# Store the second half of the tokens in reverse order, and rework the GLA level scores, masks and stick-breaking tables to match

A Trainium2 kernel in Tile, reviewed for correctness before it was run.

## The reference

~~~python
import jax, jax.numpy as jnp
from jax import lax
import numpy as np
D_MODEL = 2048
BATCH = 1
SEQ = 256
DEPTH = 2
CHUNK = 64
Q_BLOCK = 128
N_A_LAYERS = DEPTH // 2
N_B_LAYERS = DEPTH - N_A_LAYERS
EPS = 1e-6
GLA_HEADS = 4
GLA_QK_DIM = D_MODEL // 2
GLA_V_DIM = D_MODEL
GLA_DK = GLA_QK_DIM // GLA_HEADS
GLA_DV = GLA_V_DIM // GLA_HEADS
GLA_GATE_RANK = 16
GLA_GATE_TAU = 16.0
GLA_IN_DIM = 2 * GLA_QK_DIM + 2 * GLA_V_DIM + GLA_GATE_RANK
SB_HEADS = 16
SB_HEAD_DIM = D_MODEL // SB_HEADS
SB_KV_HEADS = 4
SB_GROUP = SB_HEADS // SB_KV_HEADS
SB_KV_DIM = SB_KV_HEADS * SB_HEAD_DIM
D_FF = 4 * D_MODEL
kernel_name = "yoco_gla_stickbreaking_hybrid"
def rms_norm(x, g):
    xf = x.astype(jnp.float32)
    y = xf * lax.rsqrt(jnp.mean(xf * xf, axis=-1, keepdims=True) + EPS)
    return (y * g.astype(jnp.float32)).astype(x.dtype)
def sq_relu_mlp(x, w_up, w_down):
    return jnp.square(jax.nn.relu(x @ w_up)) @ w_down
def _to_chunks(t, n_heads, d):
    b, s, _ = t.shape
    return t.reshape(b, s // CHUNK, CHUNK, n_heads, d).transpose(1, 0, 3, 2, 4)
def gla_mixer(x, w_in, w_gate_up, b_gate, g_head, w_out):
    b, s, _ = x.shape
    proj = x @ w_in
    i0 = GLA_QK_DIM
    i1 = 2 * GLA_QK_DIM
    i2 = i1 + GLA_V_DIM
    i3 = i2 + GLA_V_DIM
    q = proj[..., :i0].astype(jnp.float32) * (GLA_DK ** -0.5)
    k = proj[..., i0:i1].astype(jnp.float32)
    v = proj[..., i1:i2].astype(jnp.float32)
    r = proj[..., i2:i3]
    a_low = proj[..., i3:]
    log_alpha = jax.nn.log_sigmoid((a_low @ w_gate_up + b_gate).astype(jnp.float32)) / GLA_GATE_TAU
    qc = _to_chunks(q, GLA_HEADS, GLA_DK)
    kc = _to_chunks(k, GLA_HEADS, GLA_DK)
    vc = _to_chunks(v, GLA_HEADS, GLA_DV)
    gc = _to_chunks(log_alpha, GLA_HEADS, GLA_DK)
    causal = jnp.tril(jnp.ones((CHUNK, CHUNK), dtype=bool))
    def step(state, inp):
        q_i, k_i, v_i, g_i = inp
        cum = jnp.cumsum(g_i, axis=-2)
        o_inter = jnp.einsum('bhik,bhkv->bhiv', q_i * jnp.exp(cum), state)
        diff = cum[:, :, :, None, :] - cum[:, :, None, :, :]
        decay = jnp.exp(jnp.where(causal[:, :, None], diff, -jnp.inf))
        scores = jnp.einsum('bhik,bhjk,bhijk->bhij', q_i, k_i, decay)
        o_intra = jnp.einsum('bhij,bhjv->bhiv', scores, v_i)
        last = cum[:, :, -1:, :]
        new_state = (jnp.exp(last[:, :, 0, :])[..., None] * state
                     + jnp.einsum('bhjk,bhjv->bhkv', k_i * jnp.exp(last - cum), v_i))
        return new_state, o_inter + o_intra
    s0 = jnp.zeros((b, GLA_HEADS, GLA_DK, GLA_DV), jnp.float32)
    _, o = lax.scan(step, s0, (qc, kc, vc, gc))
    o = o.transpose(1, 0, 3, 2, 4).reshape(b, s, GLA_HEADS, GLA_DV).astype(x.dtype)
    o = rms_norm(o, g_head)
    o = o * jax.nn.silu(r.reshape(b, s, GLA_HEADS, GLA_DV))
    return o.reshape(b, s, GLA_V_DIM) @ w_out
def shared_kv(h, g, w_kv):
    b, s, _ = h.shape
    kv = rms_norm(h, g) @ w_kv
    k = kv[..., :SB_KV_DIM].reshape(b, s, SB_KV_HEADS, SB_HEAD_DIM).transpose(0, 2, 1, 3)
    v = kv[..., SB_KV_DIM:].reshape(b, s, SB_KV_HEADS, SB_HEAD_DIM).transpose(0, 2, 1, 3)
    return k, v
def stick_breaking_mixer(x, w_q, k_sh, v_sh, w_out):
    b, s, _ = x.shape
    n_blk = s // Q_BLOCK
    q = (x @ w_q).reshape(b, s, SB_KV_HEADS, SB_GROUP, SB_HEAD_DIM)
    q = q.reshape(b, n_blk, Q_BLOCK, SB_KV_HEADS, SB_GROUP, SB_HEAD_DIM).transpose(1, 0, 3, 4, 2, 5)
    key_pos = jnp.arange(s)
    scale = SB_HEAD_DIM ** -0.5
    def one_block(args):
        q_blk, blk = args
        q_pos = blk * Q_BLOCK + jnp.arange(Q_BLOCK)
        mask = key_pos[None, :] < q_pos[:, None]
        z = jnp.einsum('bngqd,bnsd->bngqs', q_blk, k_sh).astype(jnp.float32) * scale
        log_one_minus = jnp.where(mask, -jax.nn.softplus(z), 0.0)
        tail = lax.cumsum(log_one_minus, axis=4, reverse=True) - log_one_minus
        w = jnp.where(mask, jnp.exp(jax.nn.log_sigmoid(z) + tail), 0.0)
        return jnp.einsum('bngqs,bnsd->bngqd', w.astype(v_sh.dtype), v_sh)
    o = lax.map(one_block, (q, jnp.arange(n_blk)))
    o = o.transpose(1, 0, 4, 2, 3, 5).reshape(b, s, SB_HEADS * SB_HEAD_DIM)
    return o @ w_out
def setup_inputs(seed: int = 0) -> dict:
    key = jax.random.key(seed)
    ks = jax.random.split(key, 16)
    def nrm(k, shape, fan_in):
        return jax.random.normal(k, shape, jnp.float32) * (fan_in ** -0.5)
    def gain(k, shape):
        return 1.0 + 0.01 * jax.random.normal(k, shape, jnp.float32)
    return {
        "x": jax.random.normal(ks[0], (BATCH, SEQ, D_MODEL), jnp.float32),
        "norm1_g": gain(ks[1], (DEPTH, D_MODEL)),
        "norm2_g": gain(ks[2], (DEPTH, D_MODEL)),
        "gla_w_in": nrm(ks[3], (N_A_LAYERS, D_MODEL, GLA_IN_DIM), D_MODEL),
        "gla_w_gate_up": nrm(ks[4], (N_A_LAYERS, GLA_GATE_RANK, GLA_QK_DIM), GLA_GATE_RANK),
        "gla_b_gate": 0.1 * jax.random.normal(ks[5], (N_A_LAYERS, GLA_QK_DIM), jnp.float32),
        "gla_head_g": gain(ks[6], (N_A_LAYERS, GLA_DV)),
        "gla_w_out": nrm(ks[7], (N_A_LAYERS, GLA_V_DIM, D_MODEL), GLA_V_DIM),
        "kv_norm_g": gain(ks[8], (D_MODEL,)),
        "kv_w": nrm(ks[9], (D_MODEL, 2 * SB_KV_DIM), D_MODEL),
        "sb_w_q": nrm(ks[10], (N_B_LAYERS, D_MODEL, SB_HEADS * SB_HEAD_DIM), D_MODEL),
        "sb_w_out": nrm(ks[11], (N_B_LAYERS, SB_HEADS * SB_HEAD_DIM, D_MODEL), SB_HEADS * SB_HEAD_DIM),
        "mlp_w_up": nrm(ks[12], (DEPTH, D_MODEL, D_FF), D_MODEL),
        "mlp_w_down": nrm(ks[13], (DEPTH, D_FF, D_MODEL), D_FF),
        "final_g": gain(ks[14], (D_MODEL,)),
    }
def reference(x, norm1_g, norm2_g, gla_w_in, gla_w_gate_up, gla_b_gate, gla_head_g,
              gla_w_out, kv_norm_g, kv_w, sb_w_q, sb_w_out, mlp_w_up, mlp_w_down, final_g):
    h = x
    k_sh = None
    v_sh = None
    for layer in range(DEPTH):
        if layer < N_A_LAYERS:
            h = h + gla_mixer(rms_norm(h, norm1_g[layer]), gla_w_in[layer], gla_w_gate_up[layer],
                              gla_b_gate[layer], gla_head_g[layer], gla_w_out[layer])
        else:
            if layer == N_A_LAYERS:
                k_sh, v_sh = shared_kv(h, kv_norm_g, kv_w)
            j = layer - N_A_LAYERS
            h = h + stick_breaking_mixer(rms_norm(h, norm1_g[layer]), sb_w_q[j], k_sh, v_sh, sb_w_out[j])
        h = h + sq_relu_mlp(rms_norm(h, norm2_g[layer]), mlp_w_up[layer], mlp_w_down[layer])
    return rms_norm(h, final_g)
_first_inputs = setup_inputs
def setup_inputs(seed=0):
    import zlib
    import numpy as np
    out = dict(_first_inputs(seed))
    spreads = {}
    factors = {'norm1_g': 4.491, 'norm2_g': 5.073, 'gla_head_g': 8.0, 'kv_norm_g': 8.0, 'final_g': 5.561}
    for name, (base, spread) in spreads.items():
        noise = np.random.default_rng([zlib.crc32(name.encode()), seed]).standard_normal(out[name].shape)
        drawn = base * np.exp(spread * noise) if base else spread * noise
        out[name] = __import__('jax').numpy.asarray(drawn.astype(out[name].dtype))
    for name, factor in factors.items():
        out[name] = (out[name] * factor).astype(out[name].dtype)
    return out
_narrow_inputs = setup_inputs
def setup_inputs(seed=0):
    out = dict(_narrow_inputs(seed))
    wider = {'norm2_g': 4.46, 'gla_head_g': 4.25, 'kv_norm_g': 9.81, 'final_g': 6.28}
    for name, times in wider.items():
        mean = out[name].mean()
        out[name] = (mean + times * (out[name] - mean)).astype(out[name].dtype)
    return out
_drawn_inputs = setup_inputs
def setup_inputs(seed=0):
    import zlib
    import numpy as np
    out = dict(_drawn_inputs(seed))
    spreads = {}
    factors = {}
    for name, (base, spread) in spreads.items():
        noise = np.random.default_rng([zlib.crc32(name.encode()), seed]).standard_normal(out[name].shape)
        drawn = base * np.exp(spread * noise) if base else spread * noise
        out[name] = __import__('jax').numpy.asarray(drawn.astype(out[name].dtype))
    for name, factor in factors.items():
        out[name] = (out[name] * factor).astype(out[name].dtype)
    return out
~~~

## The kernel before

This version passed the check below.

~~~python
import math
from contextlib import ExitStack
import concourse.bass as bass
import concourse.tile as tile
from concourse import mybir
from concourse._compat import with_exitstack
F32 = mybir.dt.float32
F32R = mybir.dt.float32r
U8 = mybir.dt.uint8
U32 = mybir.dt.uint32
AF = mybir.ActivationFunctionType
ALU = mybir.AluOpType
AX = mybir.AxisListType
P = 128
D = 2048
KT = D // P
T = 256
NT = T // P
FF = 8192
NQ = FF // D
CH = 512
NCH = D // CH
EPS = 1e-6
GLA_H = 4
DK = 256
DV = 512
TAU = 16.0
LEVELS = (64, 32, 16, 8, 4, 2, 1)
KVH = 4
GRP = 4
HD = 128
@with_exitstack
def yoco_kernel(ctx: ExitStack, tc: tile.TileContext, a: dict):
    nc = tc.nc
    V, S, PE = nc.vector, nc.scalar, nc.tensor
    S.preload_act_table_set("natural_log_exp_and_others")
    const = ctx.enter_context(tc.tile_pool(name="const", bufs=1))
    actp = ctx.enter_context(tc.tile_pool(name="actp", bufs=1))
    wraw = ctx.enter_context(tc.tile_pool(name="wraw", bufs=3))
    wsp = [[ctx.enter_context(tc.tile_pool(name=f"ws{k}{n}", bufs=1)) for n in range(3)] for k in "hl"]
    tmp = ctx.enter_context(tc.tile_pool(name="tmp", bufs=11))
    half = ctx.enter_context(tc.tile_pool(name="half", bufs=4))
    stat = ctx.enter_context(tc.tile_pool(name="stat", bufs=3))
    actx = ctx.enter_context(tc.tile_pool(name="actx", bufs=1))
    psB = ctx.enter_context(tc.tile_pool(name="psB", bufs=2, space=bass.MemoryType.PSUM))
    psA = ctx.enter_context(tc.tile_pool(name="psA", bufs=4, space=bass.MemoryType.PSUM))
    psM = ctx.enter_context(tc.tile_pool(name="psM", bufs=2, space=bass.MemoryType.PSUM))
    def t512(name, dt=F32):
        return tmp.tile([P, 512], dt, tag="t512", name=name)
    def t256(name):
        return half.tile([P, T], F32, tag="t256", name=name)
    def psm(name):
        return psM.tile([P, 512], F32, tag="psM", name=name)
    def act_tile(name, pool=None):
        return (pool or actp).tile([P, KT, 2 * T], F32R, tag="act", name=name)
    def x_tile(name, skip):
        t = actx.tile([P, KT * 2 * T + 24], F32R, tag="act", name=name)
        return t[:, skip:skip + KT * 2 * T].rearrange("p (k t) -> p k t", k=KT)
    pending = []
    given = [0]
    def pump(n=1):
        for _ in range(n):
            while pending:
                try:
                    next(pending[0])
                    break
                except StopIteration:
                    pending.pop(0)
    def drain(n=None):
        while pending and (n is None or given[0] - len(pending) < n):
            pump()
    def give(gen):
        given[0] += 1
        pending.append(gen)
    def out_order(w):
        return [w[c, i] for c in (0, 1) for i in range(3)] + [w[c, 3] for c in (0, 1)] + \
            [w[c, i] for c in (2, 3) for i in range(4)]
    plan = []
    place = {}
    def plan_mlp(up, down):
        for q in range(NQ):
            unit_plan([up[q * KT + f] for f in range(KT)], X_AT)
            plan.extend(down[q, c, i] for c in range(NCH) for i in range(4))
    ROOM = 96
    BASE = [[120, 88, 56], [24, 120, 88]]
    X_AT, XG_AT, KV_AT = 32, 56, 120
    def unit_plan(units, at):
        for u in units:
            place[len(plan)] = at
            plan.append(u)
    def split_weights(i):
        two = []
        at = place.get(i // 2)
        for k, name in enumerate(("wh", "wl")):
            to = 120 if at is None else at - (16 if k == 0 else 0)
            skip = (to - BASE[k][i % 3]) % 128
            if skip > ROOM:
                skip -= 64
            two.append(wsp[k][i % 3].tile([P, 1024 + ROOM], F32R, tag="w", name=name)[:, skip:skip + 1024])
        return two
    for hd in range(GLA_H):
        qk = [a["w_q"][2 * hd], a["w_q"][2 * hd + 1], a["w_k"][2 * hd], a["w_k"][2 * hd + 1]]
        if hd == 0:
            plan += [w[hd, i] for i in range(4) for w in (a["w_v"], a["w_r"])]
            unit_plan(qk, XG_AT)
        else:
            unit_plan(qk, XG_AT)
            plan += [w[hd, i] for w in (a["w_v"], a["w_r"]) for i in range(4)]
    plan += out_order(a["w_out"])
    plan_mlp(a["w_up0"], a["w_down0"])
    unit_plan([a["w_sk"][n] for n in range(KVH)], KV_AT)
    plan += [a["w_sv"][0, i] for i in range(4)]
    unit_plan([a["w_sq"][f] for f in range(KT)], X_AT)
    plan += out_order(a["w_so"])
    plan_mlp(a["w_up1"], a["w_down1"])
    state = {"n": 0}
    ready = []
    before, between = {}, {}
    def prefetch():
        i = state["n"]
        if i == 2 * len(plan):
            return
        state["n"] += 1
        if i % 2 == 0:
            for todo in before.pop(i // 2, []):
                todo()
            raw = wraw.tile([P, 2048], F32, tag="raw", name="raw")
            for lo, hi in ((0, 512), (512, 1024), (1024, 2048)) if i == 0 else ((0, 2048),):
                nc.sync.dma_start(raw[:, lo:hi], plan[i // 2][:, lo:hi])
                for todo in between.pop((i, hi), []):
                    todo()
            state["raw"] = raw
        part = state["raw"][:, (i % 2) * 1024:(i % 2 + 1) * 1024]
        last = i - 2 * len(plan) + 8
        if last < 0:
            wh, wl = split_weights(i)
        else:
            if last == 0:
                state["stay"] = [t.rearrange("p k t -> p (k t)") for t in (act_tile("stay_h"), x_tile("stay_l", 24))]
            wh, wl = [b[:, last * 1024:(last + 1) * 1024] for b in state["stay"]]
        for lo, hi in ((0, 512), (512, 1024)) if i == 0 else ((0, 1024),):
            S.copy(wh[:, lo:hi], part[:, lo:hi])
            V.tensor_tensor(wl[:, lo:hi], part[:, lo:hi], wh[:, lo:hi].bitcast(F32), op=ALU.subtract)
        ready.append((wh, wl))
    def next_half():
        while len(ready) < 3:
            n = len(ready)
            prefetch()
            if len(ready) == n:
                break
        return ready.pop(0)
    def unit_t(act, name, steps=1):
        ps = psB.tile([P, 512], F32, tag="psB", name=name)
        for kt in range(KT):
            if kt % 8 == 0:
                wh, wl = next_half()
            o = (kt % 8) * P
            first, last = kt == 0, kt == KT - 1
            def high():
                PE.matmul(ps, wh[:, o:o + P], act[:, kt, :], start=first, stop=last)
            def low():
                PE.matmul(ps[:, 0:T], wl[:, o:o + P], act[:, kt, 0:T], start=False, stop=False)
            if first:
                high()
                low()
            else:
                low()
                high()
            if kt % 8 == 7:
                pump(steps)
        return ps
    def joined(ps, out, rows=P):
        lo = t256("lo")
        S.copy(lo[0:rows], ps[0:rows, T:2 * T])
        V.tensor_tensor(out, ps[0:rows, 0:T], lo[0:rows], op=ALU.add)
    def banks(name):
        return [psA.tile([P, 512], F32, tag="psA", name=f"{name}{t}") for t in range(NT)]
    def half_n(pss, act, kt0, part, tiles=range(NT)):
        wh, wl = part
        for k in range(2):
            kt = kt0 + k
            o = k * CH
            for t in tiles:
                xh = act[:, kt, t * P:(t + 1) * P]
                xl = act[:, kt, T + t * P:T + (t + 1) * P]
                PE.matmul(pss[t], xl, wh[:, o:o + CH], start=kt == 0, stop=False)
                PE.matmul(pss[t], xh, wh[:, o:o + CH], start=False, stop=False)
                PE.matmul(pss[t], xh, wl[:, o:o + CH], start=False, stop=kt == KT - 1)
    def unit_n(pss, act, kg, steps=1):
        for i in range(2):
            half_n(pss, act, 4 * kg + 2 * i, next_half())
            pump(steps)
    def chunk_n(act, name):
        pss = banks(name)
        for kg in range(4):
            unit_n(pss, act, kg)
        return pss
    def split(src, tile):
        hi, lo = tile("hi"), tile("lo")
        S.copy(hi, src)
        V.tensor_tensor(lo, src, hi.bitcast(F32), op=ALU.subtract)
        return hi, lo
    def product(ps, x, y, first=True, last=True):
        PE.matmul(ps, x[1], y[0], start=first, stop=False)
        PE.matmul(ps, x[0], y[0], start=False, stop=False)
        PE.matmul(ps, x[0], y[1], start=False, stop=last)
    def split512(src):
        return split(src, lambda n: t512(n, F32R))
    def rsqrt(u, out):
        n = u.shape[1]
        y = stat.tile([P, n], F32, tag=f"rs_y{n}", name="rs_y")
        z = stat.tile([P, n], F32, tag=f"rs_z{n}", name="rs_z")
        S.activation(y, u, AF.Ln)
        S.activation(y, y, AF.Exp, scale=-0.5)
        V.tensor_tensor(z, y, y, op=ALU.mult)
        V.tensor_tensor(z, z, u, op=ALU.mult)
        V.tensor_scalar(z, z, -0.5, 1.5, op0=ALU.mult, op1=ALU.add)
        V.tensor_tensor(out, y, z, op=ALU.mult)
    ident = const.tile([P, P], F32, name="ident")
    ones = const.tile([P, P], F32, name="ones")
    gains = const.tile([P, 5, KT], F32, name="gains")
    bgate = const.tile([P, 8], F32, name="bgate")
    gla = ExitStack()
    glap = gla.enter_context(tc.tile_pool(name="glap", bufs=1))
    lmask = glap.tile([P, len(LEVELS) * 64], F32, name="lmask")
    wgate = glap.tile([96, 1024], F32R, name="wgate")
    headg = glap.tile([P, DV], F32, name="headg")
    scanm = glap.tile([P, 2 * T], U8, name="scanm")
    alow = glap.tile([96, T], F32R, name="alow")
    gate_raw = []
    def g512(kind, bufs, name):
        return glap.tile([P, 512], F32, tag=kind, name=name, bufs=bufs)
    h = const.tile([P, NT, D], F32, name="h")
    G_N1A, G_N2A, G_KV, G_N1B, G_N2B = range(5)
    xg = x_tile("xg", 24)
    xr = actp.tile([P, KT, T], F32, tag="act", name="xr")
    def take_in(lo, hi):
        nc.sync.dma_start(xr[:, lo:hi], a["xT"][:, lo:hi])
        for kt in range(lo, hi):
            g = gains[:, G_N1A, kt:kt + 1]
            top = xg[:, kt, 0:T]
            if kt < 4 and kt % 2:
                V.tensor_scalar(top, xr[:, kt], g, None, op0=ALU.mult)
            else:
                S.activation(top, xr[:, kt], AF.Copy, scale=g)
            V.scalar_tensor_tensor(xg[:, kt, T:2 * T], xr[:, kt], g, top.bitcast(F32), op0=ALU.mult, op1=ALU.subtract)
    def constants():
        nc.sync.dma_start(ident, a["ident"])
        nc.sync.dma_start(bgate, a["b_gate"])
        nc.sync.dma_start(headg, a["head_g"].partition_broadcast(P))
        nc.sync.dma_start(lmask, a["lmask"])
    def gate_loads():
        gate_raw.extend(t512(n) for n in ("wg0", "wg1", "wa"))
        for c in range(2):
            nc.sync.dma_start(gate_raw[c][0:96], a["w_gate"][:, c * 512:(c + 1) * 512])
        nc.sync.dma_start(gate_raw[2][:, 0:KT * 16], a["w_a"])
    nc.sync.dma_start(gains, a["gains"])
    V.memset(ones, 1.0)
    V.memset(scanm, 1)
    V.memset(scanm.rearrange("p (a t) -> p a t", t=P)[:, :, 0:1], 0)
    before[0] = [lambda: take_in(0, 2)]
    between[0, 512] = [lambda: take_in(2, 4)]
    before[2] = [lambda: take_in(4, 8)]
    before[3] = [lambda: take_in(8, 12)]
    before[4] = [lambda: take_in(12, 16)]
    before[7] = [lambda: nc.sync.dma_start(h[:, 0], a["x"][0:P])]
    before[8] = [lambda: nc.sync.dma_start(h[:, 1], a["x"][P:2 * P]), lambda: give(first_rstd())]
    before[9] = [constants, gate_loads]
    def squares(ssq, c, tiles=range(NT)):
        for t in tiles:
            junk = t512("junk")
            S.activation(junk, h[:, t, c * CH:(c + 1) * CH], AF.Square, accum_out=ssq[:, t, c:c + 1])
    def rstd_of(ssq, out):
        u = stat.tile([P, NT], F32, tag="u", name="u")
        V.reduce_sum(u, ssq, axis=AX.X)
        V.tensor_scalar(u, u, 1.0 / D, EPS, op0=ALU.mult, op1=ALU.add)
        rsqrt(u, out)
    def spread(col, out, scale):
        ps = psm("spread")
        dg = t256("dg")
        for t in range(NT):
            V.tensor_scalar(dg[:, t * P:(t + 1) * P], ident, col[:, t:t + 1], scale, op0=ALU.mult, op1=ALU.mult)
        PE.matmul(ps[:, 0:T], ones, dg, start=True, stop=True)
        V.tensor_copy(out, ps[:, 0:T])
    def feed(c, targets):
        for j2 in range(2):
            ps = psm("tr")
            for j in range(2):
                f = c * 4 + j2 * 2 + j
                for t in range(NT):
                    PE.transpose(ps[:, j * T + t * P:j * T + (t + 1) * P], h[:, t, f * P:(f + 1) * P], ident)
            for j in range(2):
                f = c * 4 + j2 * 2 + j
                src = ps[:, j * T:(j + 1) * T]
                for act, gi in targets:
                    g = gains[:, gi, f:f + 1]
                    S.activation(act[:, f, 0:T], src, AF.Copy, scale=g)
                    V.scalar_tensor_tensor(act[:, f, T:2 * T], src, g, act[:, f, 0:T].bitcast(F32),
                                           op0=ALU.mult, op1=ALU.subtract)
    rstd0 = stat.tile([P, NT], F32, tag="rstd", name="rstd0")
    nrstd0 = stat.tile([P, NT], F32, tag="nrstd", name="nrstd0")
    rq2 = stat.tile([P, NT], F32, tag="rq2", name="rq2")
    rbc0 = const.tile([P, T], F32, tag="rbc", name="rbc0")
    def first_rstd():
        ssq0 = stat.tile([P, NT, NCH], F32, tag="ssq", name="ssq0")
        for c in range(NCH):
            squares(ssq0, c)
            yield
        rstd_of(ssq0, rstd0)
        V.tensor_tensor(rq2, rstd0, rstd0, op=ALU.mult)
        V.tensor_scalar(rq2, rq2, DK ** -0.5, None, op0=ALU.mult)
        V.tensor_scalar(nrstd0, rstd0, -1.0, None, op0=ALU.mult)
    oT = act_tile("oT")
    def gate_weights():
        for c in range(2):
            S.copy(wgate[:, c * 512:(c + 1) * 512], gate_raw[c][0:96])
            V.tensor_tensor(wgate[64:96, c * 512:(c + 1) * 512], gate_raw[c][64:96],
                            wgate[64:96, c * 512:(c + 1) * 512].bitcast(F32), op=ALU.subtract)
        was = []
        for k in range(0, KT, 4):
            wa = t512("wa_s", F32R)
            v = wa.rearrange("p (k b c) -> p k b c", k=4, b=4)
            raw = gate_raw[2][:, k * 16:(k + 4) * 16].rearrange("p (k o c) -> p k o c", k=4, o=1)
            raw = raw.broadcast_to([P, 4, 4, 16])
            S.copy(v[:, :, :, 0:16], raw)
            V.tensor_tensor(v[:, :, :, 16:32], raw, v[:, :, :, 0:16].bitcast(F32), op=ALU.subtract)
            was.append(wa)
        return was
    def gate_rows(was):
        ps = psB.tile([P, 512], F32, tag="psB", name="alow")
        for kt in range(KT):
            PE.matmul(ps, was[kt // 4][:, kt % 4 * P:(kt % 4 + 1) * P], xg[:, kt, :], start=kt == 0, stop=kt == KT - 1)
        rows = t256("rows")
        joined(ps, rows)
        V.tensor_tensor(rows, rows, rbc0, op=ALU.mult)
        S.copy(alow, rows[0:96])
        V.tensor_tensor(alow[32:64], rows[32:64], alow[32:64].bitcast(F32), op=ALU.subtract)
    def scores(hd, qT, kT, st, sx):
        cum = g512("cum", 1, "cum")
        ab = t512("ab")
        mn = t512("mn")
        psg = psm("gate")
        for f in range(2):
            ft = 2 * hd + f
            PE.matmul(psg[:, f * T:(f + 1) * T], wgate[:, ft * P:(ft + 1) * P], alow,
                      start=f == 0, stop=f == 1, skip_group_check=True)
        for f in range(2):
            ft = 2 * hd + f
            sl = slice(f * T, (f + 1) * T)
            S.activation(ab[:, sl], psg[:, sl], AF.Abs, bias=bgate[:, ft:ft + 1])
            V.tensor_scalar(mn[:, sl], psg[:, sl], bgate[:, ft:ft + 1], 0.0, op0=ALU.add, op1=ALU.min)
        yield
        S.activation(ab, ab, AF.Exp, scale=-1.0)
        S.activation(ab, ab, AF.Ln, bias=1.0)
        V.tensor_tensor(mn, mn, ab, op=ALU.subtract)
        yield
        V.tensor_tensor_scan(cum, scanm, mn, 0.0, op0=ALU.mult, op1=ALU.add)
        yield
        cumv = cum.rearrange("p (f t) -> p f t", f=2)
        e = t512("e0").rearrange("p (f t) -> p f t", f=2)
        V.tensor_tensor(e[:, :, 0:P], cumv[:, :, P - 1:P].broadcast_to([P, 2, P]), cumv[:, :, 0:P], op=ALU.subtract)
        V.tensor_copy(e[:, :, P:T], cumv[:, :, P:T])
        S.activation(e, e, AF.Exp, scale=1.0 / TAU)
        V.tensor_tensor(e[:, :, 0:P], e[:, :, 0:P], kT[:, :, 0:P], op=ALU.mult)
        V.tensor_tensor(e[:, :, P:T], e[:, :, P:T], qT[:, :, P:T], op=ALU.mult)
        yield
        psx = psm("cross")
        for i in range(3):
            for f in range(2):
                if i < 2:
                    lhs, rhs = kT[:, f, i * P:(i + 1) * P], qT[:, f, i * P:(i + 1) * P]
                else:
                    lhs, rhs = e[:, f, 0:P], e[:, f, P:T]
                PE.matmul(psx[:, i * P:(i + 1) * P], lhs, rhs, start=i == 0 and f == 0, stop=i == 2 and f == 1,
                          skip_group_check=True)
        for t in range(NT):
            V.tensor_tensor(st[t], psx[:, t * P:(t + 1) * P], ident, op=ALU.mult)
        S.copy(sx, psx[:, 2 * P:3 * P])
        yield
        for lv, s in enumerate(LEVELS):
            if lv % 4 == 0:
                ps = psm("lev").rearrange("p (l t c) -> p l t c", l=4, t=NT)
            n = min(4, len(LEVELS) - lv // 4 * 4)
            e = t512("e")
            ev = e.rearrange("p (a w s) -> p a w s", w=2, s=s)
            cv = cum.rearrange("p (a w s) -> p a w s", w=2, s=s)
            qv = qT.rearrange("p f t -> p (f t)").rearrange("p (a w s) -> p a w s", w=2, s=s)
            kv = kT.rearrange("p f t -> p (f t)").rearrange("p (a w s) -> p a w s", w=2, s=s)
            ref = cv[:, :, 0, s - 1:s].broadcast_to([P, 256 // s, s])
            V.tensor_tensor(ev[:, :, 0], ref, cv[:, :, 0], op=ALU.subtract)
            V.tensor_tensor(ev[:, :, 1], cv[:, :, 1], ref, op=ALU.subtract)
            S.activation(e, e, AF.Exp, scale=1.0 / TAU)
            V.tensor_tensor(ev[:, :, 0], ev[:, :, 0], kv[:, :, 0], op=ALU.mult)
            V.tensor_tensor(ev[:, :, 1], ev[:, :, 1], qv[:, :, 1], op=ALU.mult)
            for t in range(NT):
                for f in range(2):
                    et = e[:, f * T + t * P:f * T + (t + 1) * P]
                    PE.matmul(ps[:, lv % 4, t], et, et.rearrange("p (a w s) -> p a w s", w=2, s=s)[:, :, 1],
                              start=lv % 4 == 0 and t == 0 and f == 0, stop=lv % 4 == n - 1 and t == 1 and f == 1,
                              skip_group_check=True)
            yield
            if lv % 4 == n - 1:
                for l in range(n):
                    r = LEVELS[lv - n + 1 + l]
                    m = lmask[:, (lv - n + 1 + l) * 64:(lv - n + 2 + l) * 64].bitcast(U32)
                    for t in range(NT):
                        V.copy_predicated(st[t].rearrange("p (a w s) -> p a w s", w=2, s=r)[:, :, 1],
                                          m.rearrange("p (a s) -> p a s", s=r),
                                          ps[:, l, t].rearrange("p (a s) -> p a s", s=r))
                yield
    def outputs(hd, st, sx, vv, gs):
        parts = []
        for i, src in enumerate((*st, sx)):
            parts.append(split(src, lambda n: half.tile([P, P], F32R, tag=f"sc_{n}{i}", name=f"sc_{n}", bufs=1)))
        yield
        for t in range(NT):
            po = psm("o")
            if t == 0:
                product(po, parts[0], vv[0])
            else:
                product(po, parts[2], vv[0], last=False)
                product(po, parts[1], vv[1], first=False)
            junk = t512("junk")
            so = stat.tile([P, 1], F32, tag="so", name="so")
            S.activation(junk, po, AF.Square, accum_out=so)
            yield
            V.tensor_scalar(so, so, rstd0[:, t:t + 1], 1.0 / DV, op0=ALU.mult, op1=ALU.mult)
            V.tensor_scalar(so, so, rstd0[:, t:t + 1], EPS, op0=ALU.mult, op1=ALU.add)
            fo = stat.tile([P, 1], F32, tag="fo", name="fo")
            rsqrt(so, fo)
            V.tensor_tensor(fo, fo, rstd0[:, t:t + 1], op=ALU.mult)
            V.scalar_tensor_tensor(gs[t], po, fo, gs[t], op0=ALU.mult, op1=ALU.mult)
            yield
        for j2 in range(2):
            ps = psm("otr")
            for j in range(2):
                for t in range(NT):
                    c = (j2 * 2 + j) * P
                    PE.transpose(ps[:, j * T + t * P:j * T + (t + 1) * P], gs[t][:, c:c + P], ident)
            f = hd * 4 + j2 * 2
            pv = ps.rearrange("p (j t) -> p j t", j=2)
            S.copy(oT[:, f:f + 2, 0:T], pv)
            V.tensor_tensor(oT[:, f:f + 2, T:2 * T], pv, oT[:, f:f + 2, 0:T].bitcast(F32), op=ALU.subtract)
            yield
    def values(pss):
        vv = []
        for t in range(NT):
            hi, lo = [glap.tile([P, 512], F32R, tag="vv", name=n, bufs=5) for n in ("v_hi", "v_lo")]
            S.activation(hi, pss[t], AF.Copy, scale=rq2[:, t:t + 1])
            V.scalar_tensor_tensor(lo, pss[t], rq2[:, t:t + 1], hi.bitcast(F32), op0=ALU.mult, op1=ALU.subtract)
            vv.append((hi, lo))
        return vv
    def gates(pss):
        gs = [g512("gs", 3, f"gs{t}") for t in range(NT)]
        for t in range(NT):
            m = t512("m")
            l = t512("l")
            S.activation(m, pss[t], AF.Relu, scale=nrstd0[:, t:t + 1])
            S.activation(l, pss[t], AF.Abs, scale=rstd0[:, t:t + 1])
            S.activation(l, l, AF.Exp, scale=-1.0)
            S.activation(l, l, AF.Ln, bias=1.0)
            V.tensor_tensor(l, l, m, op=ALU.add)
            S.activation(l, l, AF.Exp, scale=-1.0)
            V.scalar_tensor_tensor(gs[t], pss[t], rstd0[:, t:t + 1], headg, op0=ALU.mult, op1=ALU.mult)
            V.tensor_tensor(gs[t], gs[t], l, op=ALU.mult)
        return gs
    def queries_keys(middle=None):
        qT = g512("qk", 4, "qT").rearrange("p (f t) -> p f t", f=2)
        kT = g512("qk", 4, "kT").rearrange("p (f t) -> p f t", f=2)
        for dst in (qT, kT):
            for f in range(2):
                joined(unit_t(xg, "qk"), dst[:, f])
            if dst is qT and middle:
                middle()
        return qT, kT
    for hd in range(GLA_H):
        st = [half.tile([P, P], F32, tag=f"st{t}", name=f"st{t}", bufs=1) for t in range(NT)]
        sx = half.tile([P, P], F32, tag="sx", name="sx", bufs=1)
        if hd == 0:
            pv, pr = banks("v"), banks("r")
            for kg in range(4):
                unit_n(pv, xg, kg)
                unit_n(pr, xg, kg)
            was = []
            qT, kT = queries_keys(lambda: (drain(), was.extend(gate_weights())))
            vv = values(pv)
            gs = gates(pr)
            spread(rstd0, rbc0, 1.0)
            gate_rows(was)
            give(scores(hd, qT, kT, st, sx))
        else:
            qT, kT = queries_keys()
            give(scores(hd, qT, kT, st, sx))
            vv = values(chunk_n(xg, "v"))
            gs = gates(chunk_n(xg, "r"))
        give(outputs(hd, st, sx, vv, gs))
    def out_proj(act, targets, ssq):
        def finish(c, ps):
            for t in range(NT):
                hc = h[:, t, c * CH:(c + 1) * CH]
                V.tensor_tensor(hc, ps[t], hc, op=ALU.add)
            feed(c, targets)
            squares(ssq, c)
        first = [banks("op") for _ in range(2)]
        for pss in first:
            for kg in range(3):
                drain(given[0] - 3 + kg)
                unit_n(pss, act, kg, 2)
        drain()
        for c, pss in enumerate(first):
            unit_n(pss, act, 3)
            finish(c, pss)
        for c in range(2, NCH):
            finish(c, chunk_n(act, "op"))
    def mlp(act, rstd2, ssq, after, last=None):
        for q in range(NQ):
            hT = act_tile("hT", actc if q % 2 else actp)
            for f in range(KT):
                ps = unit_t(act, "up")
                s = t256("s")
                joined(ps, s)
                y = t256("y")
                V.scalar_tensor_tensor(y, s, 0.0, s, op0=ALU.max, op1=ALU.mult)
                S.copy(hT[:, f, 0:T], y)
                V.tensor_tensor(hT[:, f, T:2 * T], y, hT[:, f, 0:T].bitcast(F32), op=ALU.subtract)
            for c in range(NCH):
                if q == NQ - 1 and c == NCH - 1 and last is not None:
                    last(hT)
                    return
                ps = chunk_n(hT, "dn")
                for t in range(NT):
                    hc = h[:, t, c * CH:(c + 1) * CH]
                    V.scalar_tensor_tensor(hc, ps[t], rstd2[:, t:t + 1], hc, op0=ALU.mult, op1=ALU.add)
                if q == NQ - 1:
                    squares(ssq, c)
                    after(c)
    def stats(name):
        return stat.tile([P, NT, NCH], F32, tag="ssq", name=name)
    def squared_rstd(ssq, name):
        r = stat.tile([P, NT], F32, tag="rstd", name=name)
        rstd_of(ssq, r)
        r2 = stat.tile([P, NT], F32, tag="rstd2", name=name + "2")
        V.tensor_tensor(r2, r, r, op=ALU.mult)
        return r, r2
    ssq = stats("ssq1")
    xm = x_tile("xm", 0)
    out_proj(oT, [(xm, G_N2A)], ssq)
    _, r2 = squared_rstd(ssq, "rstd1")
    gla.close()
    late = ctx.enter_context(tc.tile_pool(name="late", bufs=1))
    ones_r = late.tile([P, P], F32R, name="ones_r")
    upper = late.tile([P, P], F32R, name="upper")
    sbias = late.tile([P, P], F32, name="sbias")
    nc.gpsimd.memset(late.tile([P, 64], F32, name="edge"), 0.0)
    up = t256("up")[:, 0:P]
    nc.sync.dma_start(sbias, a["sbias"])
    nc.sync.dma_start(up, a["upper"])
    V.tensor_copy(upper, up)
    V.tensor_copy(ones_r, ones)
    actc = ctx.enter_context(tc.tile_pool(name="actc", bufs=1))
    ssq = stats("ssq2")
    holder = {}
    def feed_attention(c):
        if c == 0:
            holder["kv"] = act_tile("xkv")
            holder["q"] = x_tile("xq", 0)
        feed(c, [(holder["kv"], G_KV), (holder["q"], G_N1B)])
    mlp(xm, r2, ssq, feed_attention)
    xkv, xq = holder["kv"], holder["q"]
    rstd, _ = squared_rstd(ssq, "rstd2")
    rbc = const.tile([P, T], F32, tag="rbc", name="rbc1")
    spread(rstd, rbc, HD ** -0.5)
    kvs = const.tile([P, 2048], F32, tag="kvs", name="kvs")
    for n in range(KVH):
        joined(unit_t(xkv, "sk"), kvs[:, n * T:(n + 1) * T])
    ps = chunk_n(xkv, "sv")
    for t in range(NT):
        V.tensor_scalar(kvs[:, 1024 + t * 512:1536 + t * 512], ps[t], rstd[:, t:t + 1], None, op0=ALU.mult)
    both = act_tile("both").rearrange("p k t -> p (k t)")
    kv_h, kv_l = both[:, 0:2048], both[:, 2048:4096]
    for lo, hi in ((0, 1024), (1024, 2048)):
        S.copy(kv_h[:, lo:hi], kvs[:, lo:hi])
        V.tensor_tensor(kv_l[:, lo:hi], kvs[:, lo:hi], kv_h[:, lo:hi].bitcast(F32), op=ALU.subtract)
    def keys(n, kt):
        o = n * T + kt * P
        return kv_h[:, o:o + P], kv_l[:, o:o + P]
    def vals(n, kt):
        o = 1024 + kt * 512 + n * HD
        return kv_h[:, o:o + HD], kv_l[:, o:o + HD]
    oT2 = act_tile("oT2", actc)
    bias4 = sbias.rearrange("p (o t) -> p o t", o=1).broadcast_to([P, GRP, P])
    def sticks(n, qs):
        heads = slice(n * GRP, (n + 1) * GRP)
        def score(qt, kt):
            pz = psm("z")
            product(pz, keys(n, kt), qr[qt])
            rk = rstd[:, kt:kt + 1]
            z = t512("z")
            if kt == qt:
                V.scalar_tensor_tensor(z.rearrange("p (g t) -> p g t", g=GRP),
                                       pz.rearrange("p (g t) -> p g t", g=GRP), rk, bias4,
                                       op0=ALU.mult, op1=ALU.add)
            else:
                S.activation(z, pz, AF.Copy, scale=rk)
            return z
        def soft(z):
            ab, sp = t512("ab"), t512("sp")
            S.activation(ab, z, AF.Abs)
            S.activation(ab, ab, AF.Exp, scale=-1.0)
            S.activation(ab, ab, AF.Ln, bias=1.0)
            S.activation(sp, z, AF.Relu)
            V.tensor_tensor(sp, sp, ab, op=ALU.add)
            return split512(sp)
        def weigh(z, own, later=None):
            pt = psm("tail")
            PE.matmul(pt, upper, own[0], start=True, stop=False)
            PE.matmul(pt, upper, own[1], start=False, stop=later is None)
            if later is not None:
                PE.matmul(pt, ones_r, later[0], start=False, stop=False)
                PE.matmul(pt, ones_r, later[1], start=False, stop=True)
            V.tensor_tensor(z, z, pt, op=ALU.subtract)
            S.activation(z, z, AF.Exp)
            return split512(z)
        def attend(qt, ws):
            po = psm("ao")
            for kt, w in enumerate(ws):
                product(po, vals(n, kt), w, kt == 0, kt == len(ws) - 1)
            pv = po.rearrange("p (g t) -> p g t", g=GRP)
            dst = oT2[:, heads, qt * P:(qt + 1) * P]
            S.copy(dst, pv)
            V.tensor_tensor(oT2[:, heads, T + qt * P:T + (qt + 1) * P], pv, dst.bitcast(F32), op=ALU.subtract)
        qr = [split512(qs[0])]
        yield
        z0 = score(0, 0)
        yield
        qr.append(split512(qs[1]))
        yield
        z1 = score(1, 1)
        s0 = soft(z0)
        yield
        z2 = score(1, 0)
        s1 = soft(z1)
        yield
        w0 = weigh(z0, s0)
        yield
        s2 = soft(z2)
        yield
        w1 = weigh(z1, s1)
        yield
        attend(0, [w0])
        yield
        w2 = weigh(z2, s2, s1)
        yield
        yield
        attend(1, [w2, w1])
        yield
    for n in range(KVH):
        qs = [t512(f"q{t}") for t in range(NT)]
        for g in range(GRP):
            ps = unit_t(xq, "sq", 1 + (len(pending) > 1 or g == GRP - 1))
            s = t256("s")
            joined(ps, s)
            for t in range(NT):
                V.tensor_tensor(qs[t][:, g * P:(g + 1) * P], s[:, t * P:(t + 1) * P],
                                rbc[:, t * P:(t + 1) * P], op=ALU.mult)
        give(sticks(n, qs))
    ssq = stats("ssq3")
    xm2 = x_tile("xm2", 0)
    out_proj(oT2, [(xm2, G_N2B)], ssq)
    _, r2 = squared_rstd(ssq, "rstd3")
    ssq = stats("ssq4")
    def scale_out(c):
        if c == 0:
            fg = const.tile([P, D], F32, tag="kvs", name="fg")
            nc.sync.dma_start(fg, a["final_g"].partition_broadcast(P))
            holder["fg"] = fg
        for t in range(NT):
            hc = h[:, t, c * CH:(c + 1) * CH]
            V.tensor_tensor(hc, hc, holder["fg"][:, c * CH:(c + 1) * CH], op=ALU.mult)
    def last(hT):
        pss = banks("dn")
        parts = [next_half() for _ in range(8)]
        rest = stat.tile([P, NT], F32, tag="rest", name="rest")
        V.reduce_sum(rest, ssq[:, :, 0:3], axis=AX.X)
        V.tensor_scalar(rest, rest, 1.0 / D, EPS, op0=ALU.mult, op1=ALU.add)
        for t in range(NT):
            for i, part in enumerate(parts):
                half_n(pss, hT, 2 * i, part, (t,))
            hc = h[:, t, 3 * CH:4 * CH]
            V.scalar_tensor_tensor(hc, pss[t], r2[:, t:t + 1], hc, op0=ALU.mult, op1=ALU.add)
            squares(ssq, 3, (t,))
            u = stat.tile([P, 1], F32, tag="ulast", name="ulast")
            V.scalar_tensor_tensor(u, ssq[:, t, 3:4], 1.0 / D, rest[:, t:t + 1], op0=ALU.mult, op1=ALU.add)
            rt = stat.tile([P, 1], F32, tag="rlast", name="rlast")
            rsqrt(u, rt)
            for c in range(NCH):
                hc = h[:, t, c * CH:(c + 1) * CH]
                if c == 3:
                    V.scalar_tensor_tensor(hc, hc, rt, holder["fg"][:, 3 * CH:], op0=ALU.mult, op1=ALU.mult)
                elif c == 1:
                    S.activation(hc, hc, AF.Copy, scale=rt)
                else:
                    V.tensor_scalar(hc, hc, rt, None, op0=ALU.mult)
                nc.sync.dma_start(a["out"][t * P:(t + 1) * P, c * CH:(c + 1) * CH], hc)
    mlp(xm2, r2, ssq, scale_out, last)
def _stationary(w):
    import numpy as np
    k, f = w.shape
    return np.ascontiguousarray(
        w.reshape(k // P, P, f // P, P).transpose(2, 1, 0, 3).reshape(f // P, P, k)
    )
def _moving(w):
    import numpy as np
    k, f = w.shape
    return np.ascontiguousarray(
        w.reshape(k // 512, 4, P, f // CH, CH).transpose(3, 0, 2, 1, 4).reshape(f // CH, k // 512, P, 4 * CH)
    )
def _lay_out(i):
    import numpy as np
    r = {}
    x = np.ascontiguousarray(i["x"][0])
    r["x"] = x
    r["xT"] = np.ascontiguousarray(x.T.reshape(KT, P, T).transpose(1, 0, 2))
    w_in = i["gla_w_in"][0]
    r["w_q"] = _stationary(w_in[:, 0:1024])
    r["w_k"] = _stationary(w_in[:, 1024:2048])
    r["w_v"] = _moving(w_in[:, 2048:4096])
    r["w_r"] = _moving(w_in[:, 4096:6144])
    r["w_a"] = np.ascontiguousarray(w_in[:, 6144:6160].reshape(KT, P, 16).transpose(1, 0, 2).reshape(P, KT * 16))
    r["w_gate"] = np.tile(i["gla_w_gate_up"][0], (6, 1))
    r["b_gate"] = np.ascontiguousarray(i["gla_b_gate"][0].reshape(8, P).T)
    r["head_g"] = np.ascontiguousarray(i["gla_head_g"][0])
    r["w_out"] = _moving(i["gla_w_out"][0])
    r["w_sk"] = _stationary(i["kv_w"][:, 0:512])
    r["w_sv"] = _moving(i["kv_w"][:, 512:1024])
    r["w_sq"] = _stationary(i["sb_w_q"][0])
    r["w_so"] = _moving(i["sb_w_out"][0])
    for n in range(2):
        r[f"w_up{n}"] = _stationary(i["mlp_w_up"][n])
        r[f"w_down{n}"] = np.stack([_moving(i["mlp_w_down"][n][q * D:(q + 1) * D]) for q in range(NQ)])
    g = [i["norm1_g"][0], i["norm2_g"][0], i["kv_norm_g"], i["norm1_g"][1], i["norm2_g"][1]]
    r["gains"] = np.ascontiguousarray(np.stack(g).reshape(5, KT, P).transpose(2, 0, 1))
    r["final_g"] = np.ascontiguousarray(i["final_g"])
    r["ident"] = np.eye(P, dtype=np.float32)
    at = np.arange(P)
    j, q = at[:, None], at[None, :]
    r["upper"] = (j >= q).astype(np.float32)
    r["sbias"] = np.where(j < q, 0.0, -1e30).astype(np.float32)
    lm = []
    for s in LEVELS:
        second = at[at // s % 2 == 1][None, :]
        lm.append((j // (2 * s) == second // (2 * s)) & (j // s % 2 == 0))
    r["lmask"] = np.concatenate(lm, 1).astype(np.float32)
    return r
def kernel(**inputs):
    import numpy as np
    import concourse.bacc as bacc
    from concourse.bass_utils import run_bass_kernel_spmd
    nc = bacc.Bacc("TRN2", target_bir_lowering=False, num_devices=1)
    arrays, args = {}, {}
    for name, arr in _lay_out({k: np.asarray(v) for k, v in inputs.items()}).items():
        arrays[f"in_{name}"] = arr
        args[name] = nc.dram_tensor(f"in_{name}", arr.shape, mybir.dt.from_np(arr.dtype), kind="ExternalInput").ap()
    args["out"] = nc.dram_tensor("out_0", (T, D), F32, kind="ExternalOutput").ap()
    with tile.TileContext(nc) as tc:
        yoco_kernel(tc, args)
    r = run_bass_kernel_spmd(nc, [arrays], core_ids=[0])
    return r.results[0]["out_0"].reshape(1, T, D)
~~~

## The change

The host reverses tokens 128 to 255, so that in the second tile the earlier half of every block sits at the higher index. At each GLA level the keys of tile 0 and the keys of tile 1 then use complementary halves of a block, and so do the queries of the two tiles. One 128x128 score matmul pair therefore serves both tiles, and a symmetric uint8 mask picks each tile's part. The suffix sums that the scan now gives for tile 1 are turned back into prefix differences, the stick-breaking tables get one version per tile, and the host restores the order of the output.

~~~diff
--- before.py
+++ after.py
@@ -221,9 +221,9 @@
     gains = const.tile([P, 5, KT], F32, name="gains")
     bgate = const.tile([P, 8], F32, name="bgate")
     gla = ExitStack()
     glap = gla.enter_context(tc.tile_pool(name="glap", bufs=1))
-    lmask = glap.tile([P, len(LEVELS) * 64], F32, name="lmask")
+    lmask = glap.tile([P, len(LEVELS) * P], U8, name="lmask")
     wgate = glap.tile([96, 1024], F32R, name="wgate")
     headg = glap.tile([P, DV], F32, name="headg")
     scanm = glap.tile([P, 2 * T], U8, name="scanm")
     alow = glap.tile([96, T], F32R, name="alow")
@@ -356,11 +356,16 @@
         yield
         V.tensor_tensor_scan(cum, scanm, mn, 0.0, op0=ALU.mult, op1=ALU.add)
         yield
         cumv = cum.rearrange("p (f t) -> p f t", f=2)
+        whole = stat.tile([P, 2], F32, tag="u", name="whole")
+        V.tensor_copy(whole, cumv[:, :, T - 1])
+        V.tensor_tensor(cumv[:, :, P:T], mn.rearrange("p (f t) -> p f t", f=2)[:, :, P:T], cumv[:, :, P:T],
+                        op=ALU.subtract)
         e = t512("e0").rearrange("p (f t) -> p f t", f=2)
         V.tensor_tensor(e[:, :, 0:P], cumv[:, :, P - 1:P].broadcast_to([P, 2, P]), cumv[:, :, 0:P], op=ALU.subtract)
-        V.tensor_copy(e[:, :, P:T], cumv[:, :, P:T])
+        for f in range(2):
+            V.tensor_scalar(e[:, f, P:T], cumv[:, f, P:T], whole[:, f:f + 1], 0.0, op0=ALU.add, op1=ALU.min)
         S.activation(e, e, AF.Exp, scale=1.0 / TAU)
         V.tensor_tensor(e[:, :, 0:P], e[:, :, 0:P], kT[:, :, 0:P], op=ALU.mult)
         V.tensor_tensor(e[:, :, P:T], e[:, :, P:T], qT[:, :, P:T], op=ALU.mult)
         yield
@@ -378,36 +383,35 @@
         S.copy(sx, psx[:, 2 * P:3 * P])
         yield
         for lv, s in enumerate(LEVELS):
             if lv % 4 == 0:
-                ps = psm("lev").rearrange("p (l t c) -> p l t c", l=4, t=NT)
+                ps = psm("lev").rearrange("p (l c) -> p l c", l=4)
             n = min(4, len(LEVELS) - lv // 4 * 4)
             e = t512("e")
-            ev = e.rearrange("p (a w s) -> p a w s", w=2, s=s)
-            cv = cum.rearrange("p (a w s) -> p a w s", w=2, s=s)
-            qv = qT.rearrange("p f t -> p (f t)").rearrange("p (a w s) -> p a w s", w=2, s=s)
-            kv = kT.rearrange("p f t -> p (f t)").rearrange("p (a w s) -> p a w s", w=2, s=s)
-            ref = cv[:, :, 0, s - 1:s].broadcast_to([P, 256 // s, s])
-            V.tensor_tensor(ev[:, :, 0], ref, cv[:, :, 0], op=ALU.subtract)
-            V.tensor_tensor(ev[:, :, 1], cv[:, :, 1], ref, op=ALU.subtract)
+            ek, eq = e.rearrange("p (k f a w s) -> p k f a w s", k=2, f=2, w=2, s=s)[:, 0], \
+                e.rearrange("p (k f a w s) -> p k f a w s", k=2, f=2, w=2, s=s)[:, 1]
+            cv, qv, kv = [x.rearrange("p (f t a w s) -> p f t a w s", f=2, t=NT, w=2, s=s) for x in
+                          (cum, qT.rearrange("p f t -> p (f t)"), kT.rearrange("p f t -> p (f t)"))]
+            refs = [cv[:, :, t, :, t, (s - 1, 0)[t]:(s, 1)[t]].broadcast_to([P, 2, 64 // s, s]) for t in range(NT)]
+            for t in range(NT):
+                V.tensor_tensor(ek[:, :, :, t], refs[t], cv[:, :, t, :, t], op=ALU.subtract)
+                V.tensor_tensor(eq[:, :, :, 1 - t], cv[:, :, t, :, 1 - t], refs[t], op=ALU.subtract)
             S.activation(e, e, AF.Exp, scale=1.0 / TAU)
-            V.tensor_tensor(ev[:, :, 0], ev[:, :, 0], kv[:, :, 0], op=ALU.mult)
-            V.tensor_tensor(ev[:, :, 1], ev[:, :, 1], qv[:, :, 1], op=ALU.mult)
             for t in range(NT):
-                for f in range(2):
-                    et = e[:, f * T + t * P:f * T + (t + 1) * P]
-                    PE.matmul(ps[:, lv % 4, t], et, et.rearrange("p (a w s) -> p a w s", w=2, s=s)[:, :, 1],
-                              start=lv % 4 == 0 and t == 0 and f == 0, stop=lv % 4 == n - 1 and t == 1 and f == 1,
-                              skip_group_check=True)
+                V.tensor_tensor(ek[:, :, :, t], ek[:, :, :, t], kv[:, :, t, :, t], op=ALU.mult)
+                V.tensor_tensor(eq[:, :, :, 1 - t], eq[:, :, :, 1 - t], qv[:, :, t, :, 1 - t], op=ALU.mult)
+            for f in range(2):
+                PE.matmul(ps[:, lv % 4], e[:, f * P:(f + 1) * P], e[:, T + f * P:T + (f + 1) * P],
+                          start=lv % 4 == 0 and f == 0, stop=lv % 4 == n - 1 and f == 1, skip_group_check=True)
             yield
             if lv % 4 == n - 1:
                 for l in range(n):
                     r = LEVELS[lv - n + 1 + l]
-                    m = lmask[:, (lv - n + 1 + l) * 64:(lv - n + 2 + l) * 64].bitcast(U32)
+                    m = lmask[:, (lv - n + 1 + l) * P:(lv - n + 2 + l) * P]
                     for t in range(NT):
-                        V.copy_predicated(st[t].rearrange("p (a w s) -> p a w s", w=2, s=r)[:, :, 1],
-                                          m.rearrange("p (a s) -> p a s", s=r),
-                                          ps[:, l, t].rearrange("p (a s) -> p a s", s=r))
+                        of, by, to = [x.rearrange("p (a w s) -> p a w s", w=2, s=r)[:, :, 1 - t]
+                                      for x in (ps[:, l], m, st[t])]
+                        V.copy_predicated(to, by, of)
                 yield
     def outputs(hd, st, sx, vv, gs):
         parts = []
         for i, src in enumerate((*st, sx)):
@@ -548,15 +552,16 @@
     _, r2 = squared_rstd(ssq, "rstd1")
     gla.close()
     late = ctx.enter_context(tc.tile_pool(name="late", bufs=1))
     ones_r = late.tile([P, P], F32R, name="ones_r")
-    upper = late.tile([P, P], F32R, name="upper")
-    sbias = late.tile([P, P], F32, name="sbias")
+    tails = [late.tile([P, P], F32R, name=f"tail{t}") for t in range(NT)]
+    sbias = [late.tile([P, P], F32, name=f"sbias{t}") for t in range(NT)]
     nc.gpsimd.memset(late.tile([P, 64], F32, name="edge"), 0.0)
-    up = t256("up")[:, 0:P]
-    nc.sync.dma_start(sbias, a["sbias"])
-    nc.sync.dma_start(up, a["upper"])
-    V.tensor_copy(upper, up)
+    for t in range(NT):
+        up = t256("up")[:, 0:P]
+        nc.sync.dma_start(sbias[t], a["sbias"][t])
+        nc.sync.dma_start(up, a["tails"][t])
+        V.tensor_copy(tails[t], up)
     V.tensor_copy(ones_r, ones)
     actc = ctx.enter_context(tc.tile_pool(name="actc", bufs=1))
     ssq = stats("ssq2")
     holder = {}
@@ -587,9 +592,9 @@
     def vals(n, kt):
         o = 1024 + kt * 512 + n * HD
         return kv_h[:, o:o + HD], kv_l[:, o:o + HD]
     oT2 = act_tile("oT2", actc)
-    bias4 = sbias.rearrange("p (o t) -> p o t", o=1).broadcast_to([P, GRP, P])
+    bias4 = [b.rearrange("p (o t) -> p o t", o=1).broadcast_to([P, GRP, P]) for b in sbias]
     def sticks(n, qs):
         heads = slice(n * GRP, (n + 1) * GRP)
         def score(qt, kt):
             pz = psm("z")
@@ -597,9 +602,9 @@
             rk = rstd[:, kt:kt + 1]
             z = t512("z")
             if kt == qt:
                 V.scalar_tensor_tensor(z.rearrange("p (g t) -> p g t", g=GRP),
-                                       pz.rearrange("p (g t) -> p g t", g=GRP), rk, bias4,
+                                       pz.rearrange("p (g t) -> p g t", g=GRP), rk, bias4[qt],
                                        op0=ALU.mult, op1=ALU.add)
             else:
                 S.activation(z, pz, AF.Copy, scale=rk)
             return z
@@ -610,12 +615,12 @@
             S.activation(ab, ab, AF.Ln, bias=1.0)
             S.activation(sp, z, AF.Relu)
             V.tensor_tensor(sp, sp, ab, op=ALU.add)
             return split512(sp)
-        def weigh(z, own, later=None):
+        def weigh(z, kt, own, later=None):
             pt = psm("tail")
-            PE.matmul(pt, upper, own[0], start=True, stop=False)
-            PE.matmul(pt, upper, own[1], start=False, stop=later is None)
+            PE.matmul(pt, tails[kt], own[0], start=True, stop=False)
+            PE.matmul(pt, tails[kt], own[1], start=False, stop=later is None)
             if later is not None:
                 PE.matmul(pt, ones_r, later[0], start=False, stop=False)
                 PE.matmul(pt, ones_r, later[1], start=False, stop=True)
             V.tensor_tensor(z, z, pt, op=ALU.subtract)
@@ -640,17 +645,17 @@
         yield
         z2 = score(1, 0)
         s1 = soft(z1)
         yield
-        w0 = weigh(z0, s0)
+        w0 = weigh(z0, 0, s0)
         yield
         s2 = soft(z2)
         yield
-        w1 = weigh(z1, s1)
+        w1 = weigh(z1, 1, s1)
         yield
         attend(0, [w0])
         yield
-        w2 = weigh(z2, s2, s1)
+        w2 = weigh(z2, 0, s2, s1)
         yield
         yield
         attend(1, [w2, w1])
         yield
@@ -714,12 +719,15 @@
     k, f = w.shape
     return np.ascontiguousarray(
         w.reshape(k // 512, 4, P, f // CH, CH).transpose(3, 0, 2, 1, 4).reshape(f // CH, k // 512, P, 4 * CH)
     )
+def _mirrored(x):
+    import numpy as np
+    return np.concatenate([x[:P], x[P:][::-1]])
 def _lay_out(i):
     import numpy as np
     r = {}
-    x = np.ascontiguousarray(i["x"][0])
+    x = _mirrored(i["x"][0])
     r["x"] = x
     r["xT"] = np.ascontiguousarray(x.T.reshape(KT, P, T).transpose(1, 0, 2))
     w_in = i["gla_w_in"][0]
     r["w_q"] = _stationary(w_in[:, 0:1024])
@@ -743,15 +751,12 @@
     r["final_g"] = np.ascontiguousarray(i["final_g"])
     r["ident"] = np.eye(P, dtype=np.float32)
     at = np.arange(P)
     j, q = at[:, None], at[None, :]
-    r["upper"] = (j >= q).astype(np.float32)
-    r["sbias"] = np.where(j < q, 0.0, -1e30).astype(np.float32)
-    lm = []
-    for s in LEVELS:
-        second = at[at // s % 2 == 1][None, :]
-        lm.append((j // (2 * s) == second // (2 * s)) & (j // s % 2 == 0))
-    r["lmask"] = np.concatenate(lm, 1).astype(np.float32)
+    r["tails"] = np.stack([j >= q, j <= q]).astype(np.float32)
+    r["sbias"] = np.where(np.stack([j < q, j > q]), 0.0, -1e30).astype(np.float32)
+    r["lmask"] = np.concatenate(
+        [(j // (2 * s) == q // (2 * s)) & (j // s % 2 != q // s % 2) for s in LEVELS], 1).astype(np.uint8)
     return r
 def kernel(**inputs):
     import numpy as np
     import concourse.bacc as bacc
@@ -764,5 +769,5 @@
     args["out"] = nc.dram_tensor("out_0", (T, D), F32, kind="ExternalOutput").ap()
     with tile.TileContext(nc) as tc:
         yoco_kernel(tc, args)
     r = run_bass_kernel_spmd(nc, [arrays], core_ids=[0])
-    return r.results[0]["out_0"].reshape(1, T, D)
+    return _mirrored(r.results[0]["out_0"].reshape(T, D)).reshape(1, T, D)
~~~

## The check

The check is the build for the chip, then a run in the instruction-level simulator with its race detector on. The run must end, and the outputs must be finite and agree with the reference within bounds. The ways it can end:

A. it passes
B. a data race: two accesses to the same memory (SBUF, PSUM or DRAM) that nothing orders, a PSUM bank conflict among them
C. a semaphore race: a wait that different increments can meet, or an increment or clear that is not ordered with a wait and can change what the wait sees
D. deadlock or hang: instructions wait on each other for ever, whether the build finds the cycle, the simulator stops, or the run times out
E. NaN or inf turns up in an output or on the way
F. wrong values: finite, but they differ from the reference by more than the check allows
G. a read of memory that was never written or still holds another tile's data, or an access out of bounds
H. the build refuses the kernel: no space, an operand or instruction that the hardware rules do not allow, or a check of the builder such as low-precision accumulation
I. the chip stops the program with an error

## The review, before the run

**Scan and cross term (the main numeric risk).** In tile 1 the scan yields suffix sums S(p).
- `whole` copies column `T - 1`, the tile total, before the in-place subtract overwrites it. Tile orders the read before the write.
- The subtract leaves mn(p) − S(p) = C(p) − total. Adding `whole` and taking the min with 0 gives C(p), which the cross queries need.
- Tile 0's columns are untouched, so `cumv[:, :, P - 1:P]` is still its total.
- Rounding is on the scale of the tile sum, as before.

**Levels.** Reversal maps index m to 127−m, so 2s-blocks keep their borders and w=1 becomes the earlier half.
- For t=1, `refs` takes w=1, element 0, the last moment of the earlier half. The constant −total cancels in every difference.
- Exponents are at most 0 up to rounding for `ek[..., t]` and `eq[..., 1 - t]`, so unwanted products stay finite.
- Coverage of `e`: keys w=0 (t=0) and w=1 (t=1), queries w=1 (t=0) and w=0 (t=1). All 512 columns are written before the Exp.
- The layout is k·256 + f·128 + a·2s + w·s. It matches `e[:, f * P:(f + 1) * P]` and `e[:, T + f * P:...]`.

**Operand shapes.** `cv[:, :, t, :, t]` is [P, 2, 64/s, s] and cannot merge, so it has three free dimensions. The Trainium skill's DVE scalar-operand page gives the tensor_tensor layout as three 3-D patterns, so this fits. The old `gate_weights` already passes `raw.broadcast_to([P, 4, 4, 16])` to tensor_tensor. At s=1 and s=64 only size-1 axes change.

**PSUM.** Four [P,128] outputs share one bank. Only lv%4==0, f==0 has `start`; later column groups find clear bits, overwrite, then accumulate at f=1. The Trainium skill's PSUM page allows this for disjoint columns. The second group never reads its unwritten fourth slot. `psM` lifetimes are unchanged.

**Mask.** `lmask` is true for the same 2s-block and opposite halves. Columns w=1 are true only for w=0 keys (tile 0); columns w=0 only for w=1 keys (tile 1). `copy_predicated(to, by, of)` keeps the old order of destination, mask, data. Shapes are [P, 64/r, r] throughout. The host array is uint8 [128, 896], equal to the tile, so the DMA does not cast.

**Attention.** Reversed, "key before query" is j > q, and `sbias[1]` holds that. The inclusive tail is j <= q, and `tails[1]` holds that. `weigh(z2, 0, s2, s1)` uses tile 0's table plus the whole later tile through `ones_r`. `z0` and `z1` use tables 0 and 1. Keys, values, rstd and rbc all follow storage order.

**Host.** `_mirrored` is its own inverse. Both `x` and `xT` come from the mirrored array, and the output is mirrored back. All other work is per token.

**Space.** `glap` falls from 36096 to 35200 bytes per partition. `late` plus `actc` rises from 34560 to 35584, still below the old peak. The other pools total about 176.7 KB, so the new peak is about 212320 bytes against the about 208 KiB usable that the Trainium skill's SBUF page gives. `late` grows by exactly 1024 bytes.

**Slots and lifetimes.**
- `mn` now lives one step past the scan, but the live `t512` tiles stay well under 11.
- `whole` shares tag `u` (3 buffers, same size) and is consumed without a yield between.
- Each `up` takes one of four `t256` slots.
- `out_proj` drains every generator before `gla.close()`.
- No manual semaphores exist; Tile orders all accesses.

**Least trusted place.** The predicate changes from float32 bitcast to `U32` into plain `U8`, beside 4-byte data. No shown page states the legal mask types. It is an integer, nonzero where true, and uint8 operands already work as `scanm` in the scan, so refusal seems unlikely.

A 88%, B 1%, C 0.5%, D 1%, E 1%, F 3.5%, G 1%, H 3.5%, I 0.5%
Forecast: A

## The result

The version passed the check. It also gave the right result on a Trainium2 chip.

## Which parts matter

Each of these was run through the same check:

- the change without its part at lines 225 to 362 (from `lmask = glap.tile([P, len(LEVELS) * 64], F32, name="lmask")`) of the kernel before: was refused by the build ("AssertionError: in_.size() = 114688, out.size() = 57344 in_.shape = (128, 896), out.shape = (128, 448) /   line 156, in unit_t: wh, wl = next_half() /   line 148, in next_half: prefetch()")

## Why

The pass rests on one consistent relabelling: tile 1 is stored in reverse time, and every order-dependent place was changed to match. The single left-out run settles only part of that.

**Scan.** The scan resets at column P, so in tile 1 it gives S(p), the sum from that token to the sequence's end. `V.tensor_copy(whole, cumv[:, :, T - 1])` reads the tile total first. The subtract `mn − cum` then overwrites those columns in place with C(p) − total. Tile tracks the tile accesses, so the read comes before the write. With the copy placed after the subtract, `whole` would hold C(first) − total, and every cross query would be scaled wrongly. This was not run.

**Level exponents.** In tile 1 the earlier half of a block is w=1, and its last moment is that half's element 0. That is what `(s - 1, 0)[t]:(s, 1)[t]` selects. The −total term cancels in both differences, so each exponent is at most 0 up to rounding. With `s - 1` kept for both tiles, the tile 1 reference would be the earliest moment of that half. For s above 1 the key exponents would then be 0 or more instead of 0 or less. The reference cancels in each wanted product, so this would cost numeric range and not change the algebra. This was not run.

**One matmul pair for both tiles.** Keys fill w=0 from tile 0 and w=1 from tile 1; queries fill the opposite halves. All 512 columns of `e` are therefore written before the Exp. The product also holds key-query pairs across the two tiles, which are finite and unwanted. The mask `(j // s % 2 != q // s % 2)`, together with the column choice `[:, :, 1 - t]`, drops them. With the old condition `j // s % 2 == 0` on full columns, tile 1's w=0 columns would have taken products of tile 0 keys. This was not run.

**PSUM bank.** Four [P,128] slots share one bank, and only `lv % 4 == 0 and f == 0` starts. By the PSUM rule that the review cites, a start clears the bank's written-bits, and a later matmul overwrites where the bit is clear and adds where it is set. So f=0 of slots 1 to 3 overwrites and f=1 adds. A start that ignored f would have let f=1 replace f=0 in slot 0. This was not run.

**Attention.** Reversed, "key before query" is `j > q` and the inclusive tail is `j <= q`. `sbias[1]` and `tails[1]` hold exactly these. `z2` uses tile 0's table plus all of tile 1 through `ones_r`, a sum that order does not affect.

**What the left-out run decides.** With lines 225 to 362 left as before, the build stopped at "in_.shape = (128, 896), out.shape = (128, 448)". These are the new host mask, 7·128 columns, and the old tile, 7·64. The trace through `next_half` and `prefetch` fits `before[9]`, which calls `constants`. So the tile declaration and the host array must change together.

**What stays open.** That run stopped on the mask's shape before any value was computed. It therefore says nothing about the scan rework in the same line range. No run isolates the references, the mask condition, the tables or the host reversal. That they are right is shown by the whole version, in the check and on a chip, and by the algebra.

## On a chip

This version also gave the right result on a Trainium2 chip, so the uint8 predicate and the shared-bank accumulation worked there as used here. That rests on the reported result, which shows no other inputs and no timing.

## The review in hindsight

The forecast was right. What decided it was following the reversal through each order-dependent object: the suffix sum, the reference element, the mask, the bias and the tails. The review also noticed that the constant −total "cancels in every difference", which is why the level code can use the rewritten `cum` without `whole`.

Its check that the host mask is "uint8 [128, 896], equal to the tile" turned out to be the very agreement whose absence stopped the left-out run.

Its least trusted place, the `U8` predicate, was rightly left as a small doubt. The pass shows that the builder accepts it, and the values came out right.

One step was weaker than it reads. "the live `t512` tiles stay well under 11" was stated without a count. In `scores`, `ab`, `mn` and `e0` are at most three together, and `gates` takes an `m` and an `l` per tile. In head 0 the three `gate_raw` tiles and the four `wa_s` tiles use the tag too, and `junk` is taken in several places. A tally over the users of the tag that can be live together with `mn` would have supported the point.

## What to carry to other kernels

When the storage order of data changes, list everything that depends on order (scans, reference elements, masks, biases, triangular tables, host input and output) and rederive each one in the new order. When a mask or table changes shape, check the host array against the on-chip tile: in the run above, a 896-column array against a 448-column tile was refused by the build. When several accumulation groups share a PSUM bank, write out which matmul clears the written-bits and which ones then overwrite or add.
